# A change to a kernel

A Trainium2 kernel in raw Bass. Each change is traced through the code before it is run; then its result is given, and at the end why.

## The inputs

From the reference program:

~~~python
D_MODEL = 1024
BATCH = 1
SEQ = 512
DEPTH = 1
CHUNK = 64
N_HEADS = 8
HEAD_DIM = 64
D_ATTN = N_HEADS * HEAD_DIM
LEFT_CHUNKS = 8
BAND = (LEFT_CHUNKS + 1) * CHUNK
REL_CLIP = 128
N_REL = 2 * REL_CLIP + 1
D_CONV = D_MODEL // 2
CONV_W = 31
N_BRANCH = 2
D_IN = 2 * D_CONV + 3 * D_ATTN + N_BRANCH * D_MODEL
PEER_HEADS = 8
PEER_NKEYS = 128
PEER_N = PEER_NKEYS * PEER_NKEYS
PEER_DQ = 256
PEER_DH = PEER_DQ // 2
PEER_TOPK = 16
PEER_BLOCK = 128
EPS = 1e-6
NEG_INF = -1e30
kernel_name = 'hybrid_conv_chunkattn_peer_adaln'
_drawn_inputs = setup_inputs
def setup_inputs(seed: int = 0) -> dict:
    key = jax.random.key(seed)
    ks = jax.random.split(key, 24)
    f32 = jnp.float32
    def nrm(k, shape, scale):
        return jax.random.normal(k, shape, f32) * scale
    L, D = DEPTH, D_MODEL
    return {
        'x': nrm(ks[0], (BATCH, SEQ, D), 1.0),
        'c': nrm(ks[1], (BATCH, D), 1.0),
        'w_ada': nrm(ks[2], (L, D, 6 * D), 0.5 * D ** -0.5),
        'b_ada': nrm(ks[3], (L, 6 * D), 0.02),
        'norm1_g': 1.0 + nrm(ks[4], (L, D), 0.1),
        'norm2_g': 1.0 + nrm(ks[5], (L, D), 0.1),
        'w_in': nrm(ks[6], (L, D, D_IN), D ** -0.5),
        'conv_dw': nrm(ks[7], (L, CONV_W, D_CONV), CONV_W ** -0.5),
        'conv_b': nrm(ks[8], (L, D_CONV), 0.02),
        'conv_ln_g': 1.0 + nrm(ks[9], (L, D_CONV), 0.1),
        'conv_ln_b': nrm(ks[10], (L, D_CONV), 0.02),
        'w_conv_out': nrm(ks[11], (L, D_CONV, D), D_CONV ** -0.5),
        'q_norm_g': 1.0 + nrm(ks[12], (L, HEAD_DIM), 0.1),
        'k_norm_g': 1.0 + nrm(ks[13], (L, HEAD_DIM), 0.1),
        'rel_bias': nrm(ks[14], (L, N_HEADS, N_REL), 0.5),
        'w_attn_out': nrm(ks[15], (L, D_ATTN, D), D_ATTN ** -0.5),
        'w_out': nrm(ks[16], (L, D, D), D ** -0.5),
        'peer_wq': nrm(ks[17], (L, D, PEER_HEADS * PEER_DQ), D ** -0.5),
        'peer_keys': nrm(ks[18], (L, PEER_HEADS, 2, PEER_NKEYS, PEER_DH), PEER_DH ** -0.5),
        'peer_u': nrm(ks[19], (L, PEER_N, D), D ** -0.5),
        'peer_v': nrm(ks[20], (L, PEER_N, D), PEER_HEADS ** -0.5),
    }
def setup_inputs(seed=0):
    import zlib
    import numpy as np
    out = dict(_drawn_inputs(seed))
    spreads = {}
    factors = {'b_ada': 4.096,
     'norm1_g': 4.14,
     'norm2_g': 2.697,
     'conv_b': 8.0,
     'conv_ln_g': 4.216,
     'conv_ln_b': 23.077,
     'q_norm_g': 8.0,
     'k_norm_g': 8.0,
     'rel_bias': 4.995}
    for name, (base, spread) in spreads.items():
        noise = np.random.default_rng([zlib.crc32(name.encode()), seed]).standard_normal(out[name].shape)
        drawn = base * np.exp(spread * noise) if base else spread * noise
        out[name] = __import__('jax').numpy.asarray(drawn.astype(out[name].dtype))
    for name, factor in factors.items():
        out[name] = (out[name] * factor).astype(out[name].dtype)
    return out
~~~

## The kernel

This version passes the check below. Parts that the changes do not touch are left out, as marked.

~~~python
from contextlib import ExitStack
import numpy as np
import concourse.bass as bass
from concourse import mybir
ACT = mybir.ActivationFunctionType
ALU = mybir.AluOpType
AX = mybir.AxisListType
F32 = mybir.dt.float32
F32R = mybir.dt.float32r
U32 = mybir.dt.uint32
BF16 = mybir.dt.bfloat16
F16 = mybir.dt.float16
P = 128
T = 512
D = 1024
DC = D // P
TT = T // P
EPS = 1e-6
HEADS = 8
# ... lines 20 to 23 left out
PH = 8
TOPK = 16
# ... lines 26 to 28 left out
RING = 4
# ... lines 30 to 36 left out
GLU0, QK0, V0, MIX0 = 0, 8, 16, 20
# ... lines 38 to 41 left out
    if _m == GATES_FIRST - 1:
        MIX += [("out", _i) for _i in range(GATES_FIRST)]
    if _m >= GATES_FIRST:
        MIX += [("out", _m)]
Y_SUM, Y_SQ, Y_OUT = MIX0 + 7, MIX0 + 8, MIX0 + 2 * GATES_FIRST
WOUT0 = MIX0 + len(MIX)
WQ0 = WOUT0 + DC
# ... lines 49 to 55 stand in the diff
ND = T - P
DT = ND // P
GT = DT
PICKS = PH * TOPK
EARLY = 64
STEPS = SLABS - EARLY
CAND = ((0, 1, 16, 0), (1, 3, 8, 16), (4, 12, 4, 40))
# ... lines 63 to 71 left out
G_TURNS = ND // TURN_TOKENS
G_LAST = G_FIRST + G_TURNS * G_UNITS
POOL_FIRST, POOL_LAST = WQ0 + 2, FRONT + POOL_SLABS
assert G_LAST <= EARLY - 8 and G_UNITS % RING == 0
HB = 8
PARTS = 2
# ... lines 78 to 81 left out
FUSED = FRONT + EARLY
STEP0 = FUSED + 1
LAP = 4
# ... lines 85 to 94 left out
ADA = 6 * DC
# ... lines 96 to 101 left out
def block_program(nc, w_front, w_sh, w_ada, c_d, par_d, const_d, selt_d, x_d, toep_d, keys_d, u_d, v_d, u_rows_d, g_d, a_d, x2_d, out_d):
    ctx = ExitStack()
    with ctx:
        def sb(name, shape, dt=F32):
            return ctx.enter_context(nc.sbuf_tensor("sb_" + name, shape, dt))
        def sem(name):
            return ctx.enter_context(nc.semaphore(name))
        w_hi = sb("w_hi", [P, RING, 1024], F32R)
        w_lo = sb("w_lo", [P, RING, 1024], F32R)
        act_hi = sb("act_hi", [P, DC, T], F32R)
        act_lo = sb("act_lo", [P, DC, T], F32R)
        mix_hi = sb("mix_hi", [P, DC, T], F32R)
        mix_lo = sb("mix_lo", [P, DC, T], F32R)
# ... lines 115 to 122 left out
        mod = sb("mod", [P, ADA])
        small = sb("small", [P, 160])
        scr = sb("scr", [P, 13952])
        ident = const[:, 0:P]
# ... lines 127 to 140 left out
        vtok = at(0, [TT, 512])
        y = at(2048, [CC, T])
        U_W = TAPS - 1 + T
        u = at(4096, [CC, U_W])
        toep = at(6272, [2, T])
        toeps = [toep[:, 0, :], toep[:, 1, :], htok[:, 0:T], htok[:, T:2 * T]]
# ... lines 147 to 150 left out
        pt = at(r1, [2, TT, T])
        gate = at(r1, [DC, T])
        sq = at(11392, [2, T])
        rstd = at(12416, [T])
        cond = at(0, [1024])
        sqsum = (at(1024, [T]), at(10240, [T]))
        sh_w = at(2176, [DC, SH_ROW * P])
        sh_row = scr[0:1, 1536:1536 + SH_ROW * P]
        cond_col = small[:, 24:24 + DC]
        def sc(s):
            h, q = att(s)
            return at(11392 + h % 2 * (TT * (TT + 1) // 2 * P) + q * (q + 1) // 2 * P, [(q + 1) * P])
        tmp = at(12928, [2, T])
        scores = at(0, [TT, 2 * PH, NKEY])
        keys = at(8192, [2 * PH, NKEY])
        qf = at(10240, [2, T])
# ... lines 167 to 172 stand in the diff
        pos = wat(2560, 512).bitcast(U32).rearrange("p (t h k) -> p t h k", t=TT, h=PH)
        ijw = [at(o, [3, P]) for o in (12544, 11008)]
        rank = wat(3456, P).bitcast(BF16).rearrange("p (c k) -> p c k", c=2)
        ranku = wat(3712, 2 * P).bitcast(U32).rearrange("p (c k) -> p c k", c=2)
# ... lines 177 to 189 stand in the diff
        iota2 = at(13824, [P]).bitcast(F16).rearrange("p (o i b) -> p o i b", o=1, b=2)
        bw = scr[:, 11392:11392 + P * PARTS].bitcast(F16).rearrange("p (s n m t) -> p s n m t", s=2, m=PARTS, t=HB)
        ijb = scr[:, 10240:10624].bitcast(F16).rearrange("p (n m t) -> p n m t", m=2, t=HB)
        wt = at(10624, [ND])
        ga = at(11776, [2, ND])
        tiles = [[at((3 * s + k) * 4 * ND, [4 * ND]) for k in range(3)] for s in range(2)]
        g_old = [tiles[s][0].rearrange("p (n b t) -> p n b t", b=4, t=TB) for s in range(2)]
        g_new = [tiles[s][1].rearrange("p (n b t) -> p n b t", b=4, t=TB) for s in range(2)]
        a_old = [tiles[s][2].rearrange("p (b t) -> p b t", b=4) for s in range(2)]
        cf = at(9216, [2, ND])
        rows_a = x[:, :, :].rearrange("p (s a) t -> p s (a t)", s=4)
        rows_b = wide[:, :, :].rearrange("p (s a) t -> p s (a t)", s=4)
        acc = at(10240, [1024])
# ... lines 203 to 208 left out
        xend = at(0, [DC, T])
        oend = at(3 * 4 * ND, [DT, 1024])
# ... lines 211 to 223 left out
        bank = [ctx.enter_context(nc.psum_tensor(f"bank{b}", [P, 512], F32)) for b in range(8)]
# ... lines 225 to 228 left out
        UB = bank[4:8]
# ... lines 230 to 252 left out
        w_split = sem("w_split")
        w_used = sem("w_used")
# ... lines 255 to 264 left out
        a_pre = sem("a_pre")
        a_hi = sem("a_hi")
        a_lo = sem("a_lo")
        step = sem("step")
# ... lines 269 to 299 left out
        ijt_ok = sem("ijt_ok")
# ... lines 301 to 307 left out
        c_lo = sem("c_lo")
        ht_ok = sem("ht_ok")
        ht_cp = sem("ht_cp")
        x2_out = sem("x2_out")
        x2_in = sem("x2_in")
        idx_ok = sem("idx_ok")
        row_in = [sem(f"row_in{i}") for i in range(ROWS)]
        row_used = sem("row_used")
# ... lines 316 to 318 left out
        o_sum = sem("o_sum")
        o_cp = [sem(f"o_cp{i}") for i in range(2)]
        i2_ok = sem("i2_ok")
        t3_ok = sem("t3_ok")
        fin_ok = sem("fin_ok")
# ... lines 324 to 336 left out
        def _(sp):
            for i in range(2):
                half = slice(i * DC // 2, (i + 1) * DC // 2)
                sp.dma_start(x[:, half, :], x_d[half].rearrange("c p t -> p c t")).then_inc(x_in[i], 16)
            def load(n, slot, src):
                if not isinstance(n, int) or n >= RING:
                    sp.wait_ge(w_split, n - RING + 1)
# ... lines 344 to 371 left out
            load(FUSED, FUSED % RING, u_d[EARLY:EARLY + 1]).then_inc(w_in[FUSED % RING], 16)
            def tile_free(lap, first):
                if not first:
                    sp.wait_ge(c_mul, lap * (2 * LAP) - 2 * LAP)
# ... lines 376 to 382 left out
            def old_a(lap, s, first=False):
                tile_free(lap, first)
                for i in range(2):
                    sp.wait_ge(a_out[i], lap * (16 * LAP // 2) + 16 * LAP // 2)
                sp.dma_start(a_old[s], a_d[bass.ds(lap * LAP, LAP)].rearrange("a p t -> p a t")).then_inc(at_in[s], 16)
            def lap_loads(lap, s, first=False, last=False):
                def unit_load(c, src):
                    slot = (STEP0 + c) % RING
                    load(lap * (3 * LAP) + (STEP0 + c), slot, src).then_inc(w_in[slot], 16)
                for k in range(LAP):
# ... lines 393 to 398 left out
                    if first and k == 0:
                        for i in range(2):
                            sp.wait_ge(gw_out[i], 16 * ND // TB // 2)
# ... lines 402 to 406 left out
                    if k == 1 and last:
                        sp.wait_ge(c_mul, 2 * LAP * (LAPS - 1))
                        sp.wait_ge(x2_out, 16)
                        sp.dma_start(xend, x2_d.rearrange("c p t -> p c t")).then_inc(x2_in, 16)
# ... lines 411 to 416 left out
            for m in range(DC):
                sp.wait_ge(fin_ok, m + 1)
                sp.dma_start(out_d[m], xend[:, m, :]).then_inc(out_in[m % 2], 16)
# ... lines 420 to 422 left out
        def _(pool):
            pool.wait_ge(sh_sum, len(SH))
            nc.gpsimd.memset(u[:, :, 0:TAPS - 1], 0.0).then_inc(msk_ok, 1)
            for h in range(HEADS):
# ... lines 427 to 432 left out
                nc.gpsimd.memset(toeps[h % 4][0:CHUNK, T - CHUNK:T], MASKED).then_inc(msk_ok, 1)
            pool.wait_ge(o_ok, HEADS * TT)
# ... lines 435 to 440 left out
            def split_unit(n, slot):
                pool.wait_ge(w_round, n + 1)
                if isinstance(n, int):
                    pool.wait_ge(w_split, n)
                else:
                    pool.nop(nofuse=True)
                nc.gpsimd.tensor_tensor(w_lo[:, slot, :], stage[:, slot, :], w_hi[:, slot, :].bitcast(F32),
                                        ALU.subtract).then_inc(w_split, 1)
# ... lines 449 to 451 left out
            pool.dma_start(x2_d.rearrange("c p t -> p c t"), x[:, :, :]).then_inc(x2_out, 16)
# ... lines 453 to 455 left out
            pool.wait_ge(x2_out, 16)
# ... lines 457 to 462 left out
            for g in range(EARLY_DOTS):
                if g >= 3:
                    pool.wait_ge(row_used, g - 2)
                gather(EARLY_ROWS[g % 3], 0, g)
            n = 0
            for step_ in range(STEPS):
                for which in range(2):
                    for k in range(2):
                        pick = 2 * step_ + k + (0 if which else EARLY_DOTS)
                        if pick < PICKS:
                            if n >= ROWS:
                                pool.wait_ge(row_used, EARLY_DOTS + n - ROWS + 1)
                            elif n == 0:
                                pool.wait_ge(g_ok, ND // 4)
                            elif n == 1:
                                pool.wait_ge(row_used, EARLY_DOTS)
                            gather(n % ROWS, which, pick)
                            n += 1
        def round_unit(act, n, slot):
            act.wait_ge(w_in[slot], 16 * (n // RING + 1) if isinstance(n, int) else n[1])
            nn = n if isinstance(n, int) else n[0]
            if not isinstance(n, int) or n >= RING:
                act.wait_ge(w_used, nn - RING + 1)
            nc.scalar.activation(w_hi[:, slot, :], stage[:, slot, :], ACT.Copy).then_inc(w_round, 1)
        @block.scalar
        def _(act):
# ... lines 489 to 516 left out
            for i, (src, first, n) in enumerate(SH):
                act.wait_ge(sh_sum, i + 1)
                nc.scalar.activation(sh_row[:, first:first + n], src[0:1, 0:n], ACT.Copy).then_inc(sh_cp, 1)
# ... lines 520 to 522 left out
            nc.scalar.activation(mod[:, 0:SH_ROW], SHC[:, 0:SH_ROW], ACT.Copy).then_inc(sh_cp, 1)
# ... lines 524 to 539 left out
            def evac(n):
                pb = UB[n % 4][:, :]
                act.wait_ge(w_used, n + 1)
# ... lines 543 to 557 left out
            for tt in range(TT):
                if tt < TT - 1:
                    act.wait_ge(v_sum, tt + 1)
                else:
                    act.wait_ge(w_used, MIX0)
                nc.scalar.activation(vtok[:, tt, :], UB[tt][:, :], ACT.Copy).then_inc(v_ok, 1)
            for s in range(HEADS * TT + LAG + 1):
# ... lines 565 to 581 left out
                if r in (2 * TT, 4 * TT, 6 * TT):
                    pair = r // (2 * TT) - 1
                    act.wait_ge(o_ok, PAIR * (pair + 1))
                    nc.scalar.activation(mix_hi[:, CC + pair, :], UB[2 + pair % 2][:, :], ACT.Copy).then_inc(a_hi, 1)
                    hi += 1
            act.wait_ge(o_ok, HEADS * TT)
            nc.scalar.activation(mix_hi[:, CC + 3, :], UB[3][:, :], ACT.Copy).then_inc(a_hi, 1)
# ... lines 589 to 592 left out
            def mix_evac(n):
                kind = MIX[n - MIX0]
                if kind[0] == "gate":
                    _, m, br = kind
                    act.wait_ge(w_used, n + 1)
                    nc.scalar.activation(gate[:, m, :] if br else wide[:, m, :], UB[n % 4][:, :], ACT.Sigmoid).then_inc(sig_ok, 1)
            for n in range(MIX0, WOUT0):
# ... lines 600 to 609 left out
                if n == Y_OUT - 1:
                    for i in range(CC):
# ... lines 612 to 615 left out
                        nc.scalar.activation(mix_hi[:, i, :], y[:, i, :], ACT.Copy).then_inc(a_hi, 1)
                        hi += 1
            def merged_round(m):
                nonlocal hi
                if m == 0:
                    act.wait_ge(w_used, WOUT0 - 1)
# ... lines 622 to 637 left out
            for m in range(DC):
                norm_chunk(m, DC, small[:, 16 + m:17 + m], mod[:, 3 * DC + m:3 * DC + m + 1])
                if m in (5, DC - 1):
                    half = int(m == DC - 1)
                    act.wait_ge(ht_ok, 4 * half + 4)
                    nc.scalar.activation(htok[:, half * 512:half * 512 + 512], XB[half][:, :], ACT.Copy).then_inc(ht_cp, 1)
            def wq_evac(c):
                n = WQ0 + c
                act.wait_ge(w_used, n + 1)
                if c >= 2:
                    act.wait_ge(ks_ok, c - 1)
                nc.scalar.activation(qf[:, c % 2, :], UB[n % 4][:, :], ACT.Copy).then_inc(qf_ok, 1)
# ... lines 650 to 665 left out
            def slab(t, per, b, first=False):
                q = t * per + b
                if not first:
                    k = (b - 1) % 4
                    act.wait_ge(w_used, q + FRONT)
                    if not isinstance(q, int) or q >= 3:
                        act.wait_ge(a_out[k % 2], (t * (per // 2) + (b - 1) // 2) * 16)
                    nc.scalar.activation(ga[:, k % 2, :], UB[k][:, 0:ND], ACT.Gelu).then_inc(ge_ok, 1)
# ... lines 674 to 679 left out
            def list_copies(tt, pos):
                act.wait_ge(ijt_ok, tt + 1)
# ... lines 682 to 696 left out
            def g_turn(it, first):
                for b in range(G_UNITS):
# ... lines 699 to 701 left out
                    for j in [2 * n + k for n in share(TURN_BATCHES, b) for k in range(2)]:
                        part, o = divmod(4 * j, TB)
                        s = part % 2
                        if o == 0 and not (first and part < 2):
                            act.wait_ge(gw_out[s], it * (16 * TURN_TOKENS // TB // 2) + 16 * (part // 2))
# ... lines 707 to 717 left out
            def c_high(idx, pos, unit):
                act.wait_ge(c_mul, idx + 1)
                act.wait_ge(w_used, unit - 3 * LAP + 1)
                nc.scalar.activation(mix_hi[:, pos % C_RING, 0:ND], cf[:, pos % 2, :], ACT.Copy).then_inc(c_hi, 1)
            def gelu_new(q, par, unit):
                act.wait_ge(w_used, unit + 1)
                nc.scalar.activation(ga[:, par, :], bank[6 + par][:, 0:ND], ACT.Gelu).then_inc(ge_ok, 1)
            def gelu_dots(lap, par):
                act.wait_ge(row_used, lap_used(lap) + (2 * PICKS_LAP - 2))
# ... lines 727 to 729 left out
            act.wait_ge(row_used, EARLY_DOTS)
            nc.scalar.activation(g3[:, 0:EARLY_DOTS], dot_early, ACT.Gelu).then_inc(g8_ok, AHEAD_LAPS)
            act.wait_ge(a_out[0], 16 * EARLY // 2)
            gelu_new(EARLY, 0, FUSED)
            def lap_ops(j, off, dots=True, last=False):
# ... lines 735 to 740 left out
                for k in range(LAP):
                    idx = lap * (2 * LAP) + 2 * k
# ... lines 743 to 749 left out
                    if isinstance(lap, int) and lap == 0 and k == 0:
                        act.wait_ge(a_out[1], 16 * EARLY // 2)
                    else:
                        act.wait_ge(c_mul, idx)
# ... lines 754 to 762 left out
            for half in range(2):
                for tt in (0, 2):
                    act.wait_ge(o_sum, half * DT + tt + 1)
                    nc.scalar.activation(oend[:, tt, half * 512:half * 512 + 512], bank[half * DT + tt][:, :],
                                         ACT.Copy).then_inc(o_cp[half], 1)
        @block.vector
        def _(dve):
            count = {"step": 0}
            def link(ins):
                count["step"] += 1
                ins.then_inc(step, 1)
                dve.wait_ge(step, count["step"])
# ... lines 775 to 778 left out
            def split_unit(n, slot):
                dve.wait_ge(w_round, n + 1)
                nc.vector.tensor_tensor(w_lo[:, slot, :], stage[:, slot, :], w_hi[:, slot, :].bitcast(F32),
                                        ALU.subtract).then_inc(w_split, 1)
# ... lines 783 to 788 left out
            def ada_unit(n, src, by, arrived, value):
                dve.wait_ge(arrived, value)
                nc.vector.tensor_tensor_reduce(src, src, by, 1.0, 0.0, ALU.mult, ALU.add,
                                               mod[:, n:n + 1]).then_inc(ada_used, 1)
# ... lines 793 to 814 left out
            def norm_scale(width, beside=None):
                count["ms"] = count.get("ms", 0) + 1
                nc.vector.tensor_scalar(rstd, STAT[:, :], 1.0 / width, EPS, ALU.mult, ALU.add).then_inc(ms_ok, 1)
# ... lines 818 to 821 left out
            def normal(m):
                nc.vector.tensor_tensor(wide[:, m, :], x[:, m, :], rstd, ALU.mult).then_inc(n_pre, 1)
# ... lines 824 to 831 left out
            for m in range(DC + 1):
                if m < DC:
# ... lines 834 to 836 left out
                    nc.vector.scalar_tensor_tensor(out=small[:, 8 + m:9 + m], in0=mod[:, DC + m:DC + m + 1],
                                                   scalar=small[:, 48 + m:49 + m], in1=col("g1", m),
                                                   op0=ALU.add, op1=ALU.mult).then_inc(mod_ok, 1)
# ... lines 840 to 844 left out
            def conv(first, n):
                for k in range(first, min(first + n, CC * TAPS)):
# ... lines 847 to 853 left out
                    else:
                        dve.wait_ge(tap_ok, k - 1)
                        ins = nc.vector.scalar_tensor_tensor(out=y[:, i, :], in0=src, scalar=wt, in1=y[:, i, :],
# ... lines 857 to 860 left out
            for n in range(MIX0):
# ... lines 862 to 866 left out
                if 0 <= j < QK0 and j % 2 == 1:
                    i = j // 2
                    dve.wait_ge(w_used, j + 1)
                    dve.wait_ge(sig_ok, i + 1)
                    nc.vector.tensor_tensor(u[:, i, TAPS - 1:], tmp[:, i % 2, :], UB[j % 4][:, :],
                                            ALU.mult).then_inc(u_ok, 1)
# ... lines 873 to 879 left out
                if n > V0:
                    for m in range((n - V0 - 1) * 3, min((n - V0) * 3, 8)):
                        dve.wait_ge(rb_ok, m + 1)
                        dve.wait_ge(qk_ok, m + 1)
                        nc.vector.scalar_tensor_tensor(out=wide[:, m, :], in0=wide[:, m, :],
                                                       scalar=small[:, 40:41] if m < 4 else col("kg"),
                                                       in1=XB[m % 2][:, :], op0=ALU.mult, op1=ALU.mult
                                                       ).then_inc(qkn_ok, 1)
                if 4 <= n < MIX0 - 1:
                    done = conv(done, 6 if n < V0 else 5)
            def o_lo(pair):
                nonlocal lo
                dve.wait_ge(a_hi, lo + 1)
                nc.vector.tensor_tensor(mix_lo[:, CC + pair, :], UB[2 + pair % 2][:, :],
                                        mix_hi[:, CC + pair, :].bitcast(F32), ALU.subtract).then_inc(a_lo, 1)
                lo += 1
            for s in range(HEADS * TT + 3):
# ... lines 897 to 901 left out
                if s < HEADS * TT:
# ... lines 903 to 907 left out
                    dve.wait_ge(msk_ok, h + 2)
                    link(nc.vector.tensor_tensor_reduce(sc(s), SB[s % 4][:, 0:n],
                                                        toeps[h % 4][:, T - n:T], 1.0, LOWEST, ALU.add, ALU.max,
                                                        small[:, 112 + s % 8:113 + s % 8]))
                    nc.vector.tensor_scalar(small[:, 120 + s % 8:121 + s % 8], small[:, 112 + s % 8:113 + s % 8], -1.0,
                                            None, ALU.mult).then_inc(sb_ok, 1)
                if r >= 0:
# ... lines 915 to 922 stand in the diff
                n = MIX0 + MIX.index(("out", m))
                dve.wait_ge(w_used, n + 1)
                dve.wait_ge(sig_ok, CC + 2 * m + 2)
                a = mark(nc.vector.tensor_tensor(wide[:, m, :], wide[:, m, :], UB[n % 4][:, :], ALU.mult))
# ... lines 927 to 932 stand in the diff
                done = conv(done, 6)
            dve.wait_ge(tap_ok, CC * TAPS)
            nc.vector.memset(small[:, 60:61], 0.0).then_inc(conv_ok, 1)
            dve.wait_ge(y_sum, 1)
            link(nc.vector.tensor_scalar(rstd, XB[0][:, :], 1.0 / 512, None, ALU.mult))
            for i in range(CC):
                nc.vector.tensor_tensor(y[:, i, :], y[:, i, :], rstd, ALU.subtract).then_inc(y_ok, 1)
            split_unit(Y_SUM + 3, (Y_SUM + 3) % RING)
            dve.wait_ge(sq_used, 2 * DC + CC)
            norm_scale(512)
            for i in range(CC):
                nc.vector.tensor_tensor(y[:, i, :], y[:, i, :], rstd, ALU.mult).then_inc(y_nrm, 1)
            split_unit(Y_SQ + 3, (Y_SQ + 3) % RING)
            for i in range(CC):
                lo_part(mix_lo[:, i, :], y[:, i, :], mix_hi[:, i, :])
            ada_at = ADA_FIRST
            for n in range(Y_OUT, WOUT0):
                split_unit(n + 2, (n + 2) % RING)
                ada_rest(ada_at)
                ada_at += 1
                if MIX[n - 1 - MIX0][0] == "out":
                    merge(MIX[n - 1 - MIX0][1])
# ... lines 955 to 957 left out
            assert ada_at == ADA_FIRST + WOUT0 - MIX0 and Y_SQ + 3 == Y_OUT + 1
# ... lines 959 to 968 left out
            for n in range(WOUT0, WQ0 + 1):
# ... lines 970 to 973 left out
                if m >= 0:
                    dve.wait_ge(w_used, n)
                    nc.vector.scalar_tensor_tensor(out=x[:, m, :], in0=UB[(n - 1) % 4][:, :],
                                                   scalar=mod[:, 2 * DC + m:2 * DC + m + 1], in1=x[:, m, :],
                                                   op0=ALU.mult, op1=ALU.add).then_inc(x2_ok, 1)
# ... lines 979 to 1045 left out
            def indices(tt, piece):
                part, rest = ((0, 0), (0, 1), (0, 2), (0, 3), (1, 2), (1, 3), (2, 2))[piece]
                pv = pos[:, tt, :, :].rearrange("p h k -> p (h k)")
                if part == 0 and rest == 0:
# ... lines 1050 to 1052 left out
                    link(nc.vector.tensor_copy(sif.rearrange("p (two r h) -> p h two r", two=2, r=TOPK),
                                               si[:, tt, :, :].rearrange("p (h two) r -> p h two r", two=2)))
                    link(nc.vector.tensor_copy(ranks[:, 0:2, :], ranku))
                r8, r4, rp = ranks[:, 0, :], ranks[:, 1, :], ranks[:, 2, :]
                if part == 0 and rest == 1:
                    link(nc.vector.tensor_scalar(r8, r8, -1.0, 0.0, ALU.add, ALU.max))
                    link(nc.vector.scalar_tensor_tensor(out=r8, in0=r4, scalar=-6.0, in1=r8, op0=ALU.add, op1=ALU.max))
                    mark(nc.vector.tensor_scalar(rstart, r8, 8.0, 8.0, ALU.mult, ALU.add))
                    mark(nc.vector.tensor_scalar(rstart2, r8, 4.0, 24.0, ALU.mult, ALU.add))
                    by_pick = rank.rearrange("p c (k h) -> p c h k", h=PH)
                    link(nc.vector.tensor_copy(by_pick[:, 0, :, :], r8.rearrange("p (h k) -> p h k", h=PH)))
                    link(nc.vector.scalar_tensor_tensor(out=rstart, in0=r8, scalar=16.0, in1=rstart, op0=ALU.mult, op1=ALU.min))
                    link(nc.vector.tensor_tensor(rstart, rstart, rstart2, ALU.min))
                    link(nc.vector.tensor_tensor(by_pick[:, 1, :, :], rp.rearrange("p (h k) -> p h k", h=PH),
                                                 rstart.rearrange("p (h k) -> p h k", h=PH), ALU.subtract))
                    if tt >= 2:
                        dve.wait_ge(ijt_ok, tt - 1)
                if part < 2 and rest == 2:
                    link(nc.vector.tensor_tensor(rank_eq.rearrange("p (r c) -> p r c", c=P),
                                                 rank[:, part:part + 1, :].to_broadcast([P, TOPK, P]),
                                                 rank_of.rearrange("p (r c) -> p r c", c=P), ALU.is_equal))
                    six = sif.rearrange("p (two r o h) -> p two r o h", two=2, r=TOPK, o=1)[:, part, :, :, :]
# ... lines 1075 to 1092 stand in the diff
                    if tt == GT:
                        i3, j3 = ijw[tt % 2][:, 0, :], ijw[tt % 2][:, 1, :]
                        mark(nc.vector.scalar_tensor_tensor(out=idx3[:, 0, :], in0=i3, scalar=float(NKEY),
                                                            in1=j3, op0=ALU.mult, op1=ALU.add))
                        mark(nc.vector.scalar_tensor_tensor(out=idx3[:, 1, :], in0=j3, scalar=float(NKEY),
                                                            in1=i3, op0=ALU.mult, op1=ALU.add))
                        link(nc.vector.tensor_copy(w3, ijw[tt % 2][:, 2, :]))
                        nc.vector.memset(small[:, 61:62], 0.0).then_inc(idx_ok, 1)
            for h in range(PH):
                topk_pair([(0, h), (1, h)])
                if h % 2:
                    topk_pair([(2, h - 1), (2, h)])
            for h in range(0, PH, 2):
                topk_pair([(GT, h), (GT, h + 1)])
            for tt in range(TT):
# ... lines 1108 to 1113 stand in the diff
                indices(0, piece)
            def weight_parts(tt):
                dve.wait_ge(ijt_cp, 3 * tt + 3)
                t = wt[:, tt * P:(tt + 1) * P].rearrange("p (n t) -> p n t", t=HB)
                part = [bw[:, tt % 2, :, m, :] for m in range(PARTS)]
                link(nc.vector.tensor_scalar(part[0], t, GATE_UNIT, None, ALU.mult))
                link(nc.vector.scalar_tensor_tensor(out=part[1], in0=t, scalar=GATE_UNIT, in1=part[0],
                                                    op0=ALU.mult, op1=ALU.subtract))
            link(nc.vector.tensor_copy(iota2, iota.rearrange("p (o i b) -> p o i b", o=1, b=1).to_broadcast([P, 1, P, 2])))
            def hot_batch(it, n, first):
                s = n % 2
                if not (first and n < 2):
# ... lines 1126 to 1132 left out
                nc.vector.tensor_tensor(hot_w[:, s, :, :, :, :], hot_j,
                                        parts.rearrange("p (m a) o b -> p m a o b", m=PARTS).to_broadcast([P, PARTS, HB // 2, P, 2]), ALU.mult
                                        ).then_inc(hot_ok, 1)
            def dot(slot, turns, out):
                dve.wait_ge(row_in[slot], turns * 16)
                nc.vector.tensor_tensor_reduce(row(slot), row(slot), htok[:, :], 1.0, 0.0, ALU.mult, ALU.add,
                                               out).then_inc(row_used, 1)
            def accumulate(slot, turns, seen, k):
# ... lines 1141 to 1143 left out
                else:
                    dve.wait_ge(row_used, seen)
                nc.vector.scalar_tensor_tensor(out=acc, in0=row(slot), scalar=w8[:, k:k + 1], in1=acc,
                                               op0=ALU.mult, op1=ALU.add).then_inc(row_used, 1)
            def c_product(idx, pos, a, g):
                if not isinstance(idx, int) or idx >= 2:
                    dve.wait_ge(c_lo, idx - 1)
                nc.vector.tensor_tensor(cf[:, pos % 2, :].rearrange("p (n t) -> p n t", t=TB),
                                        a.rearrange("p (n t) -> p n t", t=TB), g, ALU.mult).then_inc(c_mul, 1)
            def c_low(idx, pos):
                dve.wait_ge(c_hi, idx + 1)
                nc.vector.tensor_tensor(mix_lo[:, pos % C_RING, 0:ND], cf[:, pos % 2, :],
                                        mix_hi[:, pos % C_RING, 0:ND].bitcast(F32), ALU.subtract).then_inc(c_lo, 1)
            def old_product(idx, pos, turns, s, k):
                dve.wait_ge(old_in[s], turns * 16)
                dve.wait_ge(at_in[s], turns * 16)
                c_product(idx, pos, a_old[s][:, k, :], g_old[s][:, :, k, :])
            def new_product(idx, pos, turns, s, k, gelus):
                dve.wait_ge(new_in[s], turns * 16)
                dve.wait_ge(ge_ok, gelus)
                c_product(idx, pos, ga[:, k % 2, :], g_new[s][:, :, k, :])
            dve.wait_ge(ht_cp, 2)
            def early_dot(g):
                dot(EARLY_ROWS[g % 3], g // 3 + 1, dot_early[:, g:g + 1])
            def g_turn(it, first):
                weight_parts(it)
                for b in range(G_UNITS):
                    split_unit(it * G_UNITS + (FRONT + G_FIRST + b + 2), (FRONT + G_FIRST + b + 2) % RING)
                    for n in share(TURN_BATCHES, b):
# ... lines 1173 to 1179 stand in the diff
                g_turn(it, it == 0)
            for b in range(EARLY - G_LAST):
                split_unit(FRONT + G_LAST + b + 2, (FRONT + G_LAST + b + 2) % RING)
                if b < EARLY_DOTS:
                    early_dot(b)
            nc.vector.memset(acc, 0.0).then_inc(acc_zero, 1)
            split_unit(FUSED + 2, (FUSED + 2) % RING)
            old_product(0, 0, 1, 0, 0)
            c_low(0, 0)
            def lap_ops(j, off, dots=True, last=False):
                lap, s = j * 2 + off, off % 2
                turns, turns1 = j + (off // 2 + 1), j + ((off + 1) // 2 + 1)
                def split_at(c):
                    if not (last and c > 3 * LAP - 2):
                        split_unit(lap * (3 * LAP) + (STEP0 + c), (STEP0 + c) % RING)
                def add(k):
# ... lines 1196 to 1209 left out
                for k in range(LAP):
                    idx = lap * (2 * LAP) + 2 * k
                    split_at(3 * k + 2)
                    new_product(idx + 1, 2 * k + 1, turns, s, k, lap * LAP + (EARLY + k + 1))
                    take(2 * k)
                    split_at(3 * k + 3)
                    c_low(idx + 1, 2 * k + 1)
                    if not (last and k == LAP - 1):
                        if k < LAP - 1:
                            old_product(idx + 2, 2 * k + 2, turns, s, k + 1)
                        else:
                            old_product(idx + 2, 2 * k + 2, turns1, 1 - s, 0)
                    take(2 * k + 1)
                    split_at(3 * k + 4)
                    if not (last and k == LAP - 1):
                        c_low(idx + 2, 2 * k + 2)
                    if k == 0:
                        dve.wait_ge(g8_ok, lap + 1)
                        nc.vector.tensor_tensor(w8, w3[:, bass.ds(lap * PICKS_LAP, PICKS_LAP)],
                                                g3[:, bass.ds(lap * PICKS_LAP, PICKS_LAP)], ALU.mult
                                                ).then_inc(w8_ok, 1)
                        dve.wait_ge(w8_ok, lap + 1)
                    add(2 * k)
                    add(2 * k + 1)
            lap_ops(0, 0)
            with dve.Fori(0, DOT_LAPS // 2) as j:
                lap_ops(j, 1)
                lap_ops(j, 2)
            for lap in range(DOT_LAPS, LAPS):
                lap_ops(lap // 2, lap % 2, dots=False, last=(lap == LAPS - 1))
# ... lines 1240 to 1251 stand in the diff
            def sum_squares(m, n, lhs=None, out=None):
                nonlocal sums
                pe.wait_ge(sq_ok, sums + 1)
                nc.tensor.matmul(STAT[:, :] if out is None else out, ones if lhs is None else lhs,
                                 sq[:, sums % 2, :], start=(m == 0), stop=(m == n - 1)).then_inc(sq_used, 1)
                sums += 1
            def product(out, slot, dcs, rhs_hi, rhs_lo, col0=0, squares={}):
                for i, dc in enumerate(dcs):
                    for k in squares.get(i, ()):
                        sum_squares(k, CC)
                    w = slice(col0 + dc * P, col0 + (dc + 1) * P)
                    nc.tensor.matmul(out, w_hi[:, slot, w], rhs_hi[:, dc, :], start=(i == 0), stop=False)
                    nc.tensor.matmul(out, w_hi[:, slot, w], rhs_lo[:, dc, :], start=False, stop=False)
                    last = nc.tensor.matmul(out, w_lo[:, slot, w], rhs_hi[:, dc, :], start=False,
                                            stop=(i == len(dcs) - 1))
                return last
            def unit(n, squares={}):
                pe.wait_ge(w_split, n + 1)
                if n >= 4:
                    pe.wait_ge(*sums_read(n - 4))
                product(UB[n % 4][:, :], n % RING, range(DC), act_hi, act_lo, squares=squares).then_inc(w_used, 1)
            def chunk(n, width, dc, first_lo):
                pe.wait_ge(a_lo, first_lo + dc + 1)
                w = slice(dc * P, (dc + 1) * P)
                for j in range(n, n + width):
                    if dc == 0:
                        pe.wait_ge(w_split, j + 1)
# ... lines 1279 to 1284 left out
                    if dc == DC - 1:
                        last.then_inc(w_used, 1)
            def norm_sums(k):
# ... lines 1288 to 1291 left out
                pe.wait_ge(sq_ok, sums)
# ... lines 1293 to 1321 left out
            pe.wait_ge(w_split, MIX0)
# ... lines 1323 to 1330 left out
            for tt in range(TT):
# ... lines 1332 to 1344 left out
                else:
                    last.then_inc(w_used, RING)
# ... lines 1347 to 1358 left out
            def turned(r):
                pe.wait_ge(p_ok, r + 1)
                if r == 0:
                    pe.wait_ge(v_ok, TT)
# ... lines 1363 to 1387 left out
            pe.wait_ge(pt_ok, HEADS * TT)
            pe.wait_ge(sb_ok, HEADS * TT)
            def mix_unit(n):
# ... lines 1391 to 1397 left out
                pe.wait_ge(w_split, n + 1)
# ... lines 1399 to 1404 left out
                product(XB[m % 2][:, :], n % RING, range(CC, 2 * CC), mix_hi, mix_lo).then_inc(w_used, 1)
# ... lines 1406 to 1431 left out
            for m in range(DC + 2):
                if m < DC:
                    pe.wait_ge(a_pre, DC + m + 1)
                    nc.tensor.transpose(XB[m // 4][:, m % 4 * P:(m % 4 + 1) * P], wide[:, m, GT * P:(GT + 1) * P],
                                        ident).then_inc(ht_ok, 1)
# ... lines 1437 to 1440 left out
            for c in range(2, 2 * PH):
                unit(WQ0 + c)
                key_scores(c - 1)
            key_scores(2 * PH - 1)
            pe.wait_ge(sc_ok, 2 * PH)
            def slab(t, per, b):
                q = t * per + b
                pe.wait_ge(w_split, q + (FRONT + 1))
                if isinstance(q, int) and q < 4:
                    pe.wait_ge(*sums_read(FRONT - 4 + q))
                else:
                    pe.wait_ge(ge_ok, q - 3)
                product(UB[b % 4][:, 0:ND], b % RING, range(DC), act_hi[:, :, 0:ND], act_lo[:, :, 0:ND]
                        ).then_inc(w_used, 1)
            for q in range(4):
                slab(0, 4, q)
# ... lines 1457 to 1465 stand in the diff
            for q in range(LIST_SLAB // 4 * 4, G_FIRST + 1):
                if q == LIST_SLAB + 2:
                    pe.wait_ge(ijt_cp, 3)
                if q < G_FIRST:
                    slab(0, 4, q)
                if q == LIST_SLAB:
                    lists(0, q)
            def g_turn(it, first):
                for b in range(G_UNITS):
                    if b == LIST_UNIT + 2 and it + 1 < DT:
                        pe.wait_ge(ijt_cp, 3 * it + 6)
                    slab(it, G_UNITS, G_FIRST + b)
                    if b == LIST_UNIT and it + 1 < DT:
                        lists(it + 1, it * G_UNITS + G_FIRST + b)
                    for t in [n * HB + k for n in share(TURN_BATCHES, b) for k in range(HB)]:
                        j, n = t // 4, t // HB
                        if t % 4 == 0 and not (first and j < 4):
# ... lines 1483 to 1485 left out
                        for m in range(PARTS):
                            last = nc.tensor.matmul(bank[j % 4][:, (t % 4) * P:(t % 4 + 1) * P],
# ... lines 1488 to 1491 left out
                            last.then_inc(g_ok, 1)
            for it in range(G_TURNS):
                g_turn(it, it == 0)
            for q in range(G_LAST, EARLY):
                slab(0, 4, q)
            def new_slab(n, slot, par, gelus):
# ... lines 1498 to 1517 stand in the diff
                lap = j * 2 + off
# ... lines 1519 to 1541 stand in the diff
        k, n = w.shape
        return w.reshape(k // P, P, n // P, P).transpose(2, 1, 0, 3).reshape(n // P, P, k)
    def cols(v):
        return np.asarray(v).reshape(-1, P).T
    w = {k: np.asarray(v) for k, v in i.items()}
    w_in = units(w["w_in"][0])
    w_mix = np.concatenate([units(w["w_conv_out"][0]), units(w["w_attn_out"][0])], axis=2)
# ... lines 1549 to 1555 left out
    w_ada = w["w_ada"][0].T.reshape(ADA, P, D)
# ... lines 1557 to 1596 left out
~~~

## The check

Each version is built for the chip and then run in the instruction-level simulator with its race detector on. The run must end, and the outputs must be finite and agree with the reference within bounds. A version can fail by a data race, a semaphore race, a deadlock, NaN or inf, wrong values, a read of memory that it has not written, or a refusal by the build. The simulator fills memory that was never written with NaN and refuses most reads of bytes that still belong to an earlier tile.

## Change 1, to the kernel above

~~~diff
--- before.py
+++ after.py
@@ -49,7 +49,7 @@
 FRONT = WQ0 + 2 * PH
 SLABS = NKEY
 TB = 32
-AHEAD = (7, 11, 15)
+AHEAD = (HEADS * TT, HEADS * TT + 1, HEADS * TT + 2)
 LAG = 6
 PAIR = 2 * TT
 assert LAG == 6 and PAIR == 8
@@ -167,6 +167,7 @@
         wf = wide[:, :, :].rearrange("p a b -> p (a b)")
         def wat(off, n):
             return wf[:, off:off + n]
+        xf = x[:, :, :].rearrange("p a b -> p (a b)")
         sv = wat(0, 1024).rearrange("p (t c k) -> p t c k", t=TT, c=16)
         si = wat(1024, 1024).bitcast(U32).rearrange("p (t c k) -> p t c k", t=TT, c=16)
         top = wat(2048, 512).rearrange("p (t h k) -> p t h k", t=TT, h=PH)
@@ -177,13 +178,14 @@
         sif = at(12928, [P]).bitcast(BF16)
         rank_eq = scr[:, 8192:8192 + 1024].bitcast(BF16)
         rank_of = scr[:, 9216:9216 + 1024].bitcast(BF16)
+        ident16 = scr[:, 13056:13056 + P // 2].bitcast(BF16)
+        eights = xf[:, 2048:3072].bitcast(BF16).rearrange("p (c r k) -> p c r k", c=2, r=TOPK // 2)
         mr = at(12928, [2, NKEY])
         cand = at(13184, [2, CANDS])
         cand2 = at(13440, [2, CANDS])
         ranks = wat(3072, 3 * P).rearrange("p (c k) -> p c k", c=3)
         rstart, rstart2 = wat(3584, P), wat(3968, P)
         gb = at(0, [2, NKEY, TB])
-        xf = x[:, :, :].rearrange("p a b -> p (a b)")
         hot_ij = [v.bitcast(F16).rearrange("p (c a i b) -> p c a i b", c=2, a=HB // 2, b=2)
                   for v in (xf[:, 3072:4096], wat(0, 1024))]
         hot_w = xf[:, 0:1024 * PARTS].bitcast(F16).rearrange("p (s m a i b) -> p s m a i b", s=2, m=PARTS, a=HB // 2, b=2)
@@ -915,8 +917,6 @@
                     dve.wait_ge(ri_ok, r + 1)
                     nc.vector.tensor_scalar(sc(r), sc(r), small[:, 136 + r % 8:137 + r % 8],
                                             None, ALU.mult).then_inc(p_ok, 1)
-                if s in AHEAD:
-                    split_unit(MIX0 + AHEAD.index(s), (MIX0 + AHEAD.index(s)) % RING)
                 if s >= PAIR + 9 and (s - 9) % PAIR == 0:
                     o_lo((s - 9) // PAIR - 1)
             def merge(m):
@@ -927,6 +927,8 @@
                 b = mark(nc.vector.tensor_tensor(gate[:, m, :], gate[:, m, :], XB[m % 2][:, :], ALU.mult))
                 dve.wait_ge(step, b)
                 nc.vector.tensor_tensor(wide[:, m, :], wide[:, m, :], gate[:, m, :], ALU.add).then_inc(m_ok, 1)
+            for n in range(MIX0, MIX0 + len(AHEAD)):
+                split_unit(n, n % RING)
             o_lo(3)
             for n in range(MIX0, Y_SUM):
                 split_unit(n + 3, (n + 3) % RING)
@@ -1075,18 +1077,21 @@
                     by_head = rank_eq.rearrange("p (r k h) -> p r k h", r=TOPK, k=TOPK)
                     link(nc.vector.tensor_tensor(by_head, by_head, six.to_broadcast([P, TOPK, TOPK, PH]), ALU.mult))
                 if part < 2 and rest == 3:
-                    for n in (8, 4, 2):
-                        link(nc.vector.tensor_tensor(rank_eq[:, 0:n * P], rank_eq[:, 0:n * P],
-                                                     rank_eq[:, n * P:2 * n * P], ALU.add))
-                    link(nc.vector.tensor_tensor(ijw[tt % 2][:, part, :].rearrange("p (h k) -> p k h", h=PH),
-                                                 rank_eq[:, 0:P].rearrange("p (k h) -> p k h", h=PH),
-                                                 rank_eq[:, P:2 * P].rearrange("p (k h) -> p k h", h=PH), ALU.add))
+                    if tt >= 1 and part == 0:
+                        dve.wait_ge(ijt_ok, tt)
+                    sums = eights[:, part, :, :].rearrange("p r k -> p (r k)")
+                    link(nc.vector.tensor_tensor(sums, rank_eq[:, 0:8 * P], rank_eq[:, 8 * P:16 * P], ALU.add))
+                    if tt == GT:
+                        for n in (4, 2):
+                            link(nc.vector.tensor_tensor(sums[:, 0:n * P], sums[:, 0:n * P],
+                                                         sums[:, n * P:2 * n * P], ALU.add))
+                        link(nc.vector.tensor_tensor(ijw[tt % 2][:, part, :], sums[:, 0:P], sums[:, P:2 * P], ALU.add))
                 if part == 2:
                     dve.wait_ge(te_ok, tt + 1)
                     e = top[:, tt, :, :]
                     link(nc.vector.tensor_reduce(small[:, 64:72], e, AX.X, ALU.add))
                     link(nc.vector.reciprocal(small[:, 72:80], small[:, 64:72]))
-                    nc.vector.tensor_tensor(ijw[tt % 2][:, 2, :].rearrange("p (h k) -> p h k", h=PH), e,
+                    nc.vector.tensor_tensor(ijw[tt % 2][:, 2, :].rearrange("p (k h) -> p h k", h=PH), e,
                                             small[:, 72:80].rearrange("p (h o) -> p h o", o=1).to_broadcast(
                                                 [P, PH, TOPK]), ALU.mult).then_inc(ijw_ok, 1)
                     dve.wait_ge(ijw_ok, tt + 1)
@@ -1108,6 +1113,8 @@
                 below_top(tt)
             dve.wait_ge(ro_ok, 1)
             dve.wait_ge(w_split, POOL_LAST)
+            dve.wait_ge(x2_out, 16)
+            link(nc.vector.tensor_copy(ident16, ident))
             for piece in range(7):
                 if piece % 2 == 0:
                     split_unit(POOL_LAST + piece // 2, (POOL_LAST + piece // 2) % RING)
@@ -1173,7 +1180,6 @@
                         hot_batch(it, n, first)
                     if b in PIECE_UNITS:
                         indices(it + 1, PIECE_UNITS.index(b))
-            dve.wait_ge(x2_out, 16)
             for n in (4, 5):
                 split_unit(POOL_LAST + n, (POOL_LAST + n) % RING)
             for it in range(G_TURNS):
@@ -1240,12 +1246,13 @@
             for half in range(2):
                 dve.wait_ge(o_sum, half * DT + 2)
                 nc.vector.tensor_copy(oend[:, 1, half * 512:half * 512 + 512], bank[half * DT + 1][:, :]).then_inc(o_cp[half], 1)
-            dve.wait_ge(x2_in, 16)
-            for m in range(DC):
-                dve.wait_ge(t3_ok, m + 1)
-                nc.vector.scalar_tensor_tensor(out=xend[:, m, :], in0=bank[(m + 6) % 8][:, :],
-                                               scalar=mod[:, 5 * DC + m:5 * DC + m + 1], in1=xend[:, m, :],
-                                               op0=ALU.mult, op1=ALU.add).then_inc(fin_ok, 1)
+                if half == 0:
+                    dve.wait_ge(x2_in, 16)
+                for m in range(half * DC // 2, (half + 1) * DC // 2):
+                    dve.wait_ge(t3_ok, m + 1)
+                    nc.vector.scalar_tensor_tensor(out=xend[:, m, :], in0=bank[(m + 6) % 8][:, :],
+                                                   scalar=mod[:, 5 * DC + m:5 * DC + m + 1], in1=xend[:, m, :],
+                                                   op0=ALU.mult, op1=ALU.add).then_inc(fin_ok, 1)
         @block.tensor
         def _(pe):
             sums = 0
@@ -1457,9 +1464,11 @@
             def lists(tt, q):
                 pe.wait_ge(ijw_ok, tt + 1)
                 pe.wait_ge(ge_ok, q - 1)
-                for c in range(3):
-                    last = nc.tensor.transpose(UB[(q + 2) % 4][:, c * P:(c + 1) * P], ijw[tt % 2][:, c, :], ident)
-                last.then_inc(ijt_ok, 1)
+                for c in range(2):
+                    for r in range(TOPK // 2):
+                        nc.tensor.matmul(UB[(q + 2) % 4][:, c * P:(c + 1) * P], eights[:, c, r, :], ident16,
+                                         start=(r == 0), stop=(r == TOPK // 2 - 1))
+                nc.tensor.transpose(UB[(q + 2) % 4][:, 2 * P:3 * P], ijw[tt % 2][:, 2, :], ident).then_inc(ijt_ok, 1)
             with pe.Fori(1, LIST_SLAB // 4) as turn:
                 for b in range(4):
                     slab(turn, 4, b)
@@ -1498,20 +1507,42 @@
                 pe.wait_ge(w_split, n + 1)
                 pe.wait_ge(ge_ok, gelus)
                 product(bank[6 + par][:, 0:ND], slot, range(DC), act_hi[:, :, 0:ND], act_lo[:, :, 0:ND]).then_inc(w_used, 1)
-            def v_slab(n, slot, idx, c, first=False, final=False):
+            def v_half(slot, c, half, first=False, final=False):
+                w = slice(half * 512, half * 512 + 512)
+                for tt in range(DT):
+                    out, t = bank[half * DT + tt][:, :], slice(tt * P, (tt + 1) * P)
+                    nc.tensor.matmul(out, mix_hi[:, c, t], w_hi[:, slot, w], start=first, stop=False)
+                    nc.tensor.matmul(out, mix_hi[:, c, t], w_lo[:, slot, w], start=False, stop=False)
+                    last = nc.tensor.matmul(out, mix_lo[:, c, t], w_hi[:, slot, w], start=False, stop=final)
+                    if final:
+                        last.then_inc(o_sum, 1)
+                return last
+            def v_slab(n, slot, idx, c, first=False):
                 pe.wait_ge(w_split, n + 1)
                 pe.wait_ge(c_lo, idx + 1)
-                for half in range(2):
-                    w = slice(half * 512, half * 512 + 512)
-                    for tt in range(DT):
-                        out, t = bank[half * DT + tt][:, :], slice(tt * P, (tt + 1) * P)
-                        nc.tensor.matmul(out, mix_hi[:, c, t], w_hi[:, slot, w], start=first, stop=False)
-                        nc.tensor.matmul(out, mix_hi[:, c, t], w_lo[:, slot, w], start=False, stop=False)
-                        last = nc.tensor.matmul(out, mix_lo[:, c, t], w_hi[:, slot, w], start=False, stop=final)
-                        if final:
-                            last.then_inc(o_sum, 1)
-                if not final:
-                    last.then_inc(w_used, 1)
+                v_half(slot, c, 0, first)
+                v_half(slot, c, 1, first).then_inc(w_used, 1)
+            def turned_out(m):
+                out = bank[(m + 6) % 8]
+                for tt in range(DT):
+                    nc.tensor.transpose(out[:, tt * P:(tt + 1) * P], oend[:, tt, m * P:(m + 1) * P], ident)
+                nc.tensor.transpose(out[:, ND:T], acc[:, m * P:(m + 1) * P], ident).then_inc(t3_ok, 1)
+            def last_slabs(n, slots, idx, c):
+                pe.wait_ge(w_split, n + 1)
+                pe.wait_ge(c_lo, idx + 1)
+                v_half(slots[0], c, 0)
+                pe.wait_ge(w_split, n + 2)
+                pe.wait_ge(c_lo, idx + 2)
+                v_half(slots[1], c + 1, 0, final=True)
+                v_half(slots[0], c, 1)
+                pe.wait_ge(o_cp[0], DT)
+                pe.wait_ge(row_used, 2 * PICKS)
+                for m in range(DC // 2):
+                    turned_out(m)
+                v_half(slots[1], c + 1, 1, final=True)
+                pe.wait_ge(o_cp[1], DT)
+                for m in range(DC // 2, DC):
+                    turned_out(m)
             new_slab(FUSED, FUSED % RING, 0, EARLY - 1)
             pe.wait_ge(g_cp, ND // 4)
             def lap_ops(j, off, first=False, last=False):
@@ -1519,23 +1550,17 @@
                 for k in range(LAP):
                     idx, n = lap * (2 * LAP) + 2 * k, lap * (3 * LAP) + (STEP0 + 3 * k)
                     slot = (STEP0 + 3 * k) % RING
+                    if last and k == LAP - 1:
+                        last_slabs(n, (slot, (slot + 1) % RING), idx, 2 * k)
+                        break
                     v_slab(n, slot, idx, 2 * k, first=(first and k == 0))
-                    end = last and k == LAP - 1
-                    if not end:
-                        new_slab(n + 1, (slot + 1) % RING, (k + 1) % 2, lap * LAP + (EARLY + k))
-                    v_slab(n + (1 if end else 2), (slot + (1 if end else 2)) % RING, idx + 1, 2 * k + 1, final=end)
+                    new_slab(n + 1, (slot + 1) % RING, (k + 1) % 2, lap * LAP + (EARLY + k))
+                    v_slab(n + 2, (slot + 2) % RING, idx + 1, 2 * k + 1)
             lap_ops(0, 0, first=True)
             with pe.Fori(0, LAPS // 2 - 1) as j:
                 lap_ops(j, 1)
                 lap_ops(j, 2)
             lap_ops(LAPS // 2 - 1, 1, last=True)
-            pe.wait_ge(row_used, 2 * PICKS)
-            for m in range(DC):
-                pe.wait_ge(o_cp[m // 4], DT)
-                out = bank[(m + 6) % 8]
-                for tt in range(DT):
-                    nc.tensor.transpose(out[:, tt * P:(tt + 1) * P], oend[:, tt, m * P:(m + 1) * P], ident)
-                nc.tensor.transpose(out[:, ND:T], acc[:, m * P:(m + 1) * P], ident).then_inc(t3_ok, 1)
 def layouts(i):
     f = lambda a: np.ascontiguousarray(np.asarray(a))
     def units(w):
~~~

### Trace

1. Hunks in order.
   - `AHEAD` becomes (32, 33, 34).
   - `xf` is defined earlier. New `ident16` = scr words 13056..13120 as bf16. New `eights` = xf words 2048..3072 as bf16 [2, 8, 128].
   - The vector attention loop loses its `split_unit` at `AHEAD`. Three splits now stand before `o_lo(3)`, on w_round and w_split.
   - `indices` rest 3: the sums go to `eights`, with a new wait on ijt_ok, and a full reduction only for tt == GT. The weight order in `ijw[...,2,:]` becomes (k h).
   - The x2_out wait moves up, and `ident16` is filled.
   - The vector tail interleaves its halves.
   - `lists` uses 16 bf16 matmuls and one transpose into a UB bank.
   - `v_slab` is divided; `last_slabs` and `turned_out` are new (banks 0-7, o_sum, o_cp, t3_ok, w_used).

2. Does the moved split stall? Its wait is `dve.wait_ge(w_round, n + 1)` for n = 20, 21, 22. The lines where ScalarE rounds those units are left out; a use of `AHEAD` there, at s = 32, 33, 34, lies inside its `range(HEADS * TT + LAG + 1)`, 0..38. `round_unit` needs w_in and w_used >= 17..19, from units before MIX0. The loads need `w_split, n - RING + 1` = 17, 18, 19, already past, since units up to 19 are split before the attention. Nothing ScalarE needs for these rounds comes from the moved splits. The tensor queue first needs w_split 21 in `mix_unit`, after attention. The next load, n = 23, needs w_split 20 and n = 24 needs 21, which the moved splits give. Vector then runs `o_lo(3)` and splits 23 onward, so the order of w_split stays 20, 21, 22, 23. No cycle.

3. Who holds xf 2048..3072 when `eights` is written? xf is x, read by `pool.dma_start(x2_d..., x[:, :, :]).then_inc(x2_out, 16)`. The new `dve.wait_ge(x2_out, 16)` stands before the piece loop, so the read has ended. Can that wait hang? The DMA is issued between two groups of Pool splits, and vector already waits `w_split, POOL_LAST` there; three lines before the DMA are left out. The DMA reads x after x2_ok, which vector raised long before. No printed line of that path needs a later vector instruction.
   Neighbours in xf: `hot_w` takes words 0..2048 (1024 * PARTS) and `hot_ij[0]` takes 3072..4096. Neither touches 2048..3072. `rows_a` index 2 is exactly those words; a gather needs indices, and idx_ok is raised in the last piece of tt == 3, after the linked adds that read `eights`. The Pool wait itself is in left-out lines.

4. Is `eights` overwritten while the tensor queue reads it? `lists(tt)` raises ijt_ok to tt + 1. Before part 0 of tt >= 1, vector waits `ijt_ok, tt`.
   - tt = 1: waits 1, raised by lists(0) at `LIST_SLAB`, before the G turns.
   - tt = 2: waits 2, raised by lists(1) in turn 0; vector reaches it in turn 1.
   - tt = 3: waits 3, raised by lists(2) in turn 1; vector reaches it in turn 2.

   Part 1 is written later on the same queue. `lists(3)` is never issued, since `it + 1 < DT` fails, and nothing waits for ijt_ok 4. The increment sits on the transpose, behind the 16 matmuls; the Trainium skill's TensorE page states that matmuls start and complete in program order, so it covers their reads.
   In the other direction, `lists` waits ijw_ok >= tt + 1, raised after both linked sums and the linked `ident16` copy.

5. Is `ident16` safe in memory? scr 13056..13120 lies past `sif` (12928..13056) and before `iota2` (13824). It overlaps `mr` (12928..13184) and nothing of `cand` (13184 on). `mr` serves `topk_pair`, which is over; `below_top` is left out but also precedes the copy on the same in-order queue, with waits between. `ijw` ends at 12928 and `ga` at 12544. Some names of the later phase are in left-out lines; its last reader is lists(2), known complete to vector at tt = 3.

6. Shapes and values. xf[2048:3072] as bf16 is 2048 elements = 2 * 8 * 128, so k is 128. `sums` is 1024 wide; rank_eq is 2048 wide, halves 0..1024 and 1024..2048. For GT: n = 4 adds 512 to 512, n = 2 adds 256 to 256, then 128 + 128 goes to `ijw`. In-place adds share the exact output range of in0. Each pick has one nonzero among 16 ranks, an index of at most 127, exact in bf16.
   Matmul: stationary `eights[:, c, r, :]` is [token, pick], moving `ident16` is [token, token], so the output is [pick, token], as the old transpose gave. Eight accumulations per c start at r = 0. The start of c = 1 clears the bank's bits, but group 0 has already finished, and bits, not data, are cleared. The third block is a finished transpose. Both operands are bf16 in SBUF and the output is fp32 in one bank.

7. Does the pick order agree? Formerly i and j were rearranged to (h k) and the weight written (h k). Now i, j keep rank_eq's (k h) order, and the weight is written through `"p (k h) -> p h k"` with `e` indexed [h, k]. All three share (k h). For GT, `idx3` and `w3` come from the same `ijw`, so index and weight still pair. Sums over picks do not depend on order. For tt < 3, `ijw[..., 0:2, :]` is unwritten, but the printed readers take only column 2, and `i3, j3` are under `tt == GT`.

8. Tail on the tensor queue, k = 3, c = 6. `v_half(slots[0], 6, 0)` uses banks 0-2 after w_split n+1 and c_lo idx+1. Then w_split n+2 and c_lo idx+2, and `v_half(slots[1], 7, 0, final=True)` raises o_sum to 3. `v_half(slots[0], 6, 1)` uses banks 3-5. These waits equal the old ones. Then o_cp[0] >= 3: ScalarE copies tt 0 and 2, vector tt 1, three increments. `turned_out` 0..3 write banks 6, 7, 0, 1. Banks 0 and 1 are copied out; banks 6 and 7 were last read by Gelu, whose result led to c_lo idx+2, already waited. The last half accumulates in banks 3-5, disjoint from what vector reads (6, 7, 0, 1). Then o_cp[1] >= 3, and m = 4..7 write banks 2, 3, 4, 5, all copied.

9. Deadlock in the tail? Vector: bank 1 copy, x2_in, t3_ok 1..4, then o_sum 5, bank 4 copy, t3_ok 5..8. Tensor gives t3_ok 4 needing only o_cp[0] and row_used, both before vector's first wait on t3_ok. Then it gives o_sum 6 without vector. The sequence closes.
   `oend` columns 0..511 are what m = 0..3 read (m*128 < 512). Its words 4608..7680 cover tiles[1], whose last products precede c_lo idx+2, hence o_sum.

10. The lost w_used increment for unit n: who waited on it? The last round needs w_used of unit n+1-4, `c_high` of a unit 12 back, `gelu_new` its own earlier unit. No printed wait needs that final count.

11. Weighing. No fault is found. The riskiest access is `eights` in x's words, closed by the moved `dve.wait_ge(x2_out, 16)` and `dve.wait_ge(ijt_ok, tt)`. The remaining doubt sits in left-out lines (early rows, ScalarE's use of `AHEAD`). The forecast is a pass.

Verdict before the run: it passes the check (chance of passing: 84 in 100).

### Result

The version passed the check. It also gave the right result on a Trainium2 chip.

## Why change 1 passed

A near version failed with a data race:

~~~text
RaceCondition: Single-core race (core 0)
WRITE(sb_x) without proper synchronization with prior op READ(sb_x) that updates x2_out to 16, but this WRITE only waited on x2_out >= 0. The prior op is SDMA packets on SWDGE queue 0 (qPoolDynamic) engines 0,1,2,3,4,5,6,7,8,9,10,11,12,13,14,15 (#41 on engine 0).
Prior Instruction I-648 :  PL DMACopy wait:S[a_pre]>=16 out=[dt.float32@x2_scratch_set:[[512, 128], [65536, 8], [1, 512]]] in=[dt.float32@sb_x_set:[[4096, 128], [512, 8], [1, 512]]] queue=qPoolDynamic mode=Copy oob_is_err=True cce_op=AluOpType.bypass single_packet=False ant_dge_precooked=False  update:S[x2_out]+=16
[cut]
~~~

From that version to this one:

~~~diff
--- before.py
+++ after.py
@@ -1114,4 +1114,5 @@
             dve.wait_ge(ro_ok, 1)
             dve.wait_ge(w_split, POOL_LAST)
+            dve.wait_ge(x2_out, 16)
             link(nc.vector.tensor_copy(ident16, ident))
             for piece in range(7):
@@ -1180,5 +1181,4 @@
                     if b in PIECE_UNITS:
                         indices(it + 1, PIECE_UNITS.index(b))
-            dve.wait_ge(x2_out, 16)
             for n in (4, 5):
                 split_unit(POOL_LAST + n, (POOL_LAST + n) % RING)
~~~

The easiest place to break was the reuse of x. `eights = xf[:, 2048:3072]` is part of the memory that `pool.dma_start(x2_d..., x[:, :, :]).then_inc(x2_out, 16)` reads, and `indices(0, piece)` now writes it in the first piece loop. Vector's instruction order says nothing about a DMA. Its semaphore does: the Trainium skill's DMA page states that the full increment, here 16, is what shows all the data has moved.

The line that holds is `dve.wait_ge(x2_out, 16)` before `link(nc.vector.tensor_copy(ident16, ident))`. The near version had it only past the first piece loop, below the definition of `g_turn` and ahead of the splits `for n in (4, 5)`. That was early enough for `hot_w` and `hot_ij` in x, first written in the turns, but not for `eights`.

The message fits. I-648 reads sb_x and updates x2_out to 16, while the later write of sb_x had waited for x2_out >= 0, that is, not at all. The message does not name the writer; likely it is the add into `sums` in `indices(0, 3)`. Reuse after that is ordered by `dve.wait_ge(ijt_ok, tt)`, counted on a transpose behind the 16 matmuls that read `eights`.

The trace in hindsight. The forecast was right. Step 3 decided it: it matched `eights` to the x words under the x2_d copy and closed the case with the moved wait. Step 4 closed the later overwrite for tt = 1, 2 and 3.

No step's conclusion is false. Step 9 is loose in one detail: words 4608..7680 are the first two of the three tiles in `tiles[1]`, which runs to 9216, and its conclusion stands.

Step 2 (ScalarE's use of `AHEAD`), step 3 (where Pool issues the copy and gathers) and step 5 (names in the later phase) rested partly on left-out lines. The message shows the copy guarded by a_pre >= 16, which agrees with step 3's claim that no later vector instruction is needed. The pass settles these doubts for the simulator, and the correct chip run agrees.

To carry over. When a new buffer is placed in memory that an outgoing DMA still reads, find the first write under the new name and check that the wait for that DMA's full semaphore count stands before it, not merely before the older users of that memory.
